# RG-LRU gate matmuls split into four 64x64 array tiles with a half-swapped bank, and half of the weight rounding in that phase moved from ScalarE to GpSimd

A Trainium2 kernel in raw Bass, reviewed for correctness before it was run.

## The reference

~~~python
import math, functools
import jax, jax.numpy as jnp
from jax import lax
import numpy as np
D_MODEL = 1024
BATCH = 1
SEQ = 512
DEPTH = 1
DEC_BATCH = 8
DEC_SEQ = 4
PAST_LEN = 256
PAGE_SIZE = 128
D_RNN = D_MODEL
RNN_BLOCKS = 16
RNN_BLOCK_W = D_RNN // RNN_BLOCKS
CONV_W = 4
LRU_C = 8.0
N_HEADS = 8
HEAD_DIM = 64
ATT_W = N_HEADS * HEAD_DIM
IDX_HEADS = 8
IDX_DIM = 64
TOPK_MAX = 256
QBLOCK = 128
N_BUCKETS = 32
MAX_DISTANCE = 128
D_FF = ((-(-8 * D_MODEL // 3) + 255) // 256) * 256
P_DIM = 256
EPS = 1e-6
IN_WIDTHS = (D_RNN, D_RNN, ATT_W, ATT_W, ATT_W, IDX_HEADS * IDX_DIM, IDX_DIM, IDX_HEADS, D_MODEL, D_MODEL)
D_IN = sum(IN_WIDTHS)
kernel_name = 'hybrid_rglru_dsa_decoder_step'
def _split_points():
    return np.cumsum(np.array(IN_WIDTHS))[:-1].tolist()
def _rmsnorm(x, g):
    xf = x.astype(jnp.float32)
    y = xf * lax.rsqrt(jnp.mean(xf * xf, axis=-1, keepdims=True) + EPS)
    return (y * g.astype(jnp.float32)).astype(x.dtype)
def _causal_conv(x, buf, w, b):
    T = x.shape[1]
    xx = jnp.concatenate([buf.astype(x.dtype), x], axis=1)
    y = b + sum(xx[:, j:j + T] * w[j] for j in range(CONV_W))
    return y, xx[:, T:]
def _rg_lru(x, h0, w_a, b_a, w_x, b_x, lam):
    B, T, _ = x.shape
    xf = x.astype(jnp.float32)
    xb = xf.reshape(B, T, RNN_BLOCKS, RNN_BLOCK_W)
    r = jax.nn.sigmoid(jnp.einsum('btnc,ncd->btnd', xb, w_a.astype(jnp.float32)).reshape(B, T, D_RNN) + b_a.astype(jnp.float32))
    i = jax.nn.sigmoid(jnp.einsum('btnc,ncd->btnd', xb, w_x.astype(jnp.float32)).reshape(B, T, D_RNN) + b_x.astype(jnp.float32))
    log_a = LRU_C * r * jax.nn.log_sigmoid(lam.astype(jnp.float32))
    a = jnp.exp(log_a)
    u = jnp.sqrt(-jnp.expm1(2.0 * log_a)) * (i * xf)
    def step(h, au):
        h = au[0] * h + au[1]
        return h, h
    h_last, hs = lax.scan(step, h0.astype(jnp.float32), (a.swapaxes(0, 1), u.swapaxes(0, 1)))
    return hs.swapaxes(0, 1).astype(x.dtype), h_last
def _rel_bucket(n):
    max_exact = N_BUCKETS // 2
    nf = jnp.maximum(n, 1).astype(jnp.float32)
    large = max_exact + (jnp.log(nf / max_exact) / math.log(MAX_DISTANCE / max_exact) * (N_BUCKETS - max_exact)).astype(jnp.int32)
    large = jnp.minimum(large, N_BUCKETS - 1)
    return jnp.where(n < max_exact, n, large)
def _index_select(iq, iw, ik, q_pos, k_top):
    dots = jnp.einsum('bthd,bsd->bths', iq, ik).astype(jnp.float32) * IDX_DIM ** -0.5
    score = jnp.einsum('bths,bth->bts', jax.nn.relu(dots), iw.astype(jnp.float32))
    L = ik.shape[1]
    causal = jnp.arange(L, dtype=jnp.int32)[None, :] <= q_pos[:, None]
    score = jnp.where(causal[None], score, -jnp.inf)
    _, sel = lax.top_k(score, k_top)
    valid = sel <= q_pos[None, :, None]
    return sel, valid
def _sparse_attend(q, k_sel, v_sel, sel, valid, q_pos, rel_bias):
    logits = jnp.einsum('bthd,btkhd->bthk', q, k_sel).astype(jnp.float32) * HEAD_DIM ** -0.5
    bucket = _rel_bucket(jnp.maximum(q_pos[None, :, None] - sel, 0))
    bias = rel_bias.astype(jnp.float32)[bucket]
    logits = logits + bias.transpose(0, 1, 3, 2)
    logits = jnp.where(valid[:, :, None, :], logits, -jnp.inf)
    p = jax.nn.softmax(logits, axis=-1)
    return jnp.einsum('bthk,btkhd->bthd', p.astype(v_sel.dtype), v_sel)
def _take_rows(rows, idx):
    return jax.vmap(lambda r, i: r[i])(rows, idx)
def _attend_prompt(q, k, v, iq, ik, iw, *, rel_bias):
    B, T = q.shape[:2]
    k_top = min(TOPK_MAX, T // 4)
    nb = T // QBLOCK
    def to_blocks(a):
        return a.reshape((B, nb, QBLOCK) + a.shape[2:]).swapaxes(0, 1)
    def blk(args):
        qb, iqb, iwb, pos = args
        sel, valid = _index_select(iqb, iwb, ik, pos, k_top)
        return _sparse_attend(qb, _take_rows(k, sel), _take_rows(v, sel), sel, valid, pos, rel_bias)
    pos = jnp.arange(T, dtype=jnp.int32).reshape(nb, QBLOCK)
    out = lax.map(blk, (to_blocks(q), to_blocks(iq), to_blocks(iw), pos))
    return out.swapaxes(0, 1).reshape(q.shape)
def _gather_paged(pool, page_table, sel, new_rows):
    B = sel.shape[0]
    past_len = page_table.shape[1] * PAGE_SIZE
    is_past = sel < past_len
    sp = jnp.minimum(sel, past_len - 1)
    phys = jnp.take_along_axis(page_table, (sp // PAGE_SIZE).reshape(B, -1), axis=1).reshape(sel.shape)
    from_pool = pool[phys, sp % PAGE_SIZE].astype(new_rows.dtype)
    from_new = _take_rows(new_rows, jnp.clip(sel - past_len, 0, new_rows.shape[1] - 1))
    mask = is_past.reshape(is_past.shape + (1,) * (from_pool.ndim - 3))
    return jnp.where(mask, from_pool, from_new)
def _attend_sample(q, k, v, iq, ik, iw, *, rel_bias, k_pool, v_pool, ik_pool, page_table):
    B, T = q.shape[:2]
    past_len = page_table.shape[1] * PAGE_SIZE
    k_top = min(TOPK_MAX, (past_len + T) // 4)
    ik_past = ik_pool[page_table].reshape(B, past_len, IDX_DIM).astype(ik.dtype)
    ik_all = jnp.concatenate([ik_past, ik], axis=1)
    pos = past_len + jnp.arange(T, dtype=jnp.int32)
    sel, valid = _index_select(iq, iw, ik_all, pos, k_top)
    k_sel = _gather_paged(k_pool, page_table, sel, k)
    v_sel = _gather_paged(v_pool, page_table, sel, v)
    return _sparse_attend(q, k_sel, v_sel, sel, valid, pos, rel_bias)
def _layer(x, p_l, conv_buf, h0, attend, lw):
    (norm_mix, w_in, conv_w, conv_b, w_rg_a, b_rg_a, w_rg_x, b_rg_x, lam,
     w_rnn_out, w_att_out, w_o, norm_ffn, w_ffn_gate, w_ffn_up, w_ffn_down,
     norm_ple, w_ple_gate, w_ple_proj) = lw
    B, T, _ = x.shape
    h = _rmsnorm(x, norm_mix)
    z = h @ w_in
    xr, gr, q, k, v, iq, ik, iw, ga, gb = jnp.split(z, _split_points(), axis=-1)
    xc, new_buf = _causal_conv(xr, conv_buf, conv_w, conv_b)
    yr, h_last = _rg_lru(xc, h0, w_rg_a, b_rg_a, w_rg_x, b_rg_x, lam)
    branch_a = (yr * jax.nn.gelu(gr)) @ w_rnn_out
    q = q.reshape(B, T, N_HEADS, HEAD_DIM)
    k = k.reshape(B, T, N_HEADS, HEAD_DIM)
    v = v.reshape(B, T, N_HEADS, HEAD_DIM)
    iq = iq.reshape(B, T, IDX_HEADS, IDX_DIM)
    iw = iw * IDX_HEADS ** -0.5
    o = attend(q, k, v, iq, ik, iw)
    branch_b = o.reshape(B, T, ATT_W) @ w_att_out
    x = x + (jax.nn.sigmoid(ga) * branch_a + jax.nn.sigmoid(gb) * branch_b) @ w_o
    h2 = _rmsnorm(x, norm_ffn)
    x = x + (jax.nn.silu(h2 @ w_ffn_gate) * (h2 @ w_ffn_up)) @ w_ffn_down
    h3 = _rmsnorm(x, norm_ple)
    x = x + jax.nn.sigmoid(h3 @ w_ple_gate) * (p_l @ w_ple_proj)
    return x, (k, v, ik, h_last, new_buf)
def setup_inputs(seed: int = 0) -> dict:
    key = jax.random.key(seed)
    ks = jax.random.split(key, 32)
    def nrm(i, shape, scale):
        return scale * jax.random.normal(ks[i], shape, jnp.float32)
    n_pages = PAST_LEN // PAGE_SIZE
    n_used = DEC_BATCH * n_pages
    n_pool = (5 * n_used + 3) // 4
    perm = jax.random.permutation(ks[9], n_pool)
    page_table = perm[:n_used].reshape(DEC_BATCH, n_pages).astype(jnp.int32)
    a_pow = jax.random.uniform(ks[19], (DEPTH, D_RNN), jnp.float32, 0.9, 0.999)
    a_base = a_pow ** (1.0 / LRU_C)
    lru_lambda = jnp.log(a_base) - jnp.log1p(-a_base)
    return {
        'x_prompt': nrm(0, (BATCH, SEQ, D_MODEL), 1.0),
        'x_sample': nrm(1, (DEC_BATCH, DEC_SEQ, D_MODEL), 1.0),
        'p_prompt': nrm(2, (DEPTH, BATCH, SEQ, P_DIM), 1.0),
        'p_sample': nrm(3, (DEPTH, DEC_BATCH, DEC_SEQ, P_DIM), 1.0),
        'cache_k': nrm(4, (DEPTH, n_pool, PAGE_SIZE, N_HEADS, HEAD_DIM), 1.0),
        'cache_v': nrm(5, (DEPTH, n_pool, PAGE_SIZE, N_HEADS, HEAD_DIM), 1.0),
        'cache_idx_k': nrm(6, (DEPTH, n_pool, PAGE_SIZE, IDX_DIM), 1.0),
        'state_rglru_h': nrm(7, (DEPTH, DEC_BATCH, D_RNN), 0.5),
        'state_conv': nrm(8, (DEPTH, DEC_BATCH, CONV_W - 1, D_RNN), 1.0),
        'page_table': page_table,
        'rel_bias': nrm(10, (N_BUCKETS, N_HEADS), 0.5),
        'norm_mix': 1.0 + nrm(11, (DEPTH, D_MODEL), 0.05),
        'w_in': nrm(12, (DEPTH, D_MODEL, D_IN), D_MODEL ** -0.5),
        'conv_w': nrm(13, (DEPTH, CONV_W, D_RNN), CONV_W ** -0.5),
        'conv_b': nrm(14, (DEPTH, D_RNN), 0.01),
        'w_rg_a': nrm(15, (DEPTH, RNN_BLOCKS, RNN_BLOCK_W, RNN_BLOCK_W), RNN_BLOCK_W ** -0.5),
        'b_rg_a': nrm(16, (DEPTH, D_RNN), 0.01),
        'w_rg_x': nrm(17, (DEPTH, RNN_BLOCKS, RNN_BLOCK_W, RNN_BLOCK_W), RNN_BLOCK_W ** -0.5),
        'b_rg_x': nrm(18, (DEPTH, D_RNN), 0.01),
        'lru_lambda': lru_lambda,
        'w_rnn_out': nrm(20, (DEPTH, D_RNN, D_MODEL), D_RNN ** -0.5),
        'w_att_out': nrm(21, (DEPTH, ATT_W, D_MODEL), ATT_W ** -0.5),
        'w_o': nrm(22, (DEPTH, D_MODEL, D_MODEL), D_MODEL ** -0.5),
        'norm_ffn': 1.0 + nrm(23, (DEPTH, D_MODEL), 0.05),
        'w_ffn_gate': nrm(24, (DEPTH, D_MODEL, D_FF), D_MODEL ** -0.5),
        'w_ffn_up': nrm(25, (DEPTH, D_MODEL, D_FF), D_MODEL ** -0.5),
        'w_ffn_down': nrm(26, (DEPTH, D_FF, D_MODEL), D_FF ** -0.5),
        'norm_ple': 1.0 + nrm(27, (DEPTH, D_MODEL), 0.05),
        'w_ple_gate': nrm(28, (DEPTH, D_MODEL, D_MODEL), D_MODEL ** -0.5),
        'w_ple_proj': nrm(29, (DEPTH, P_DIM, D_MODEL), P_DIM ** -0.5),
        'norm_final': 1.0 + nrm(30, (D_MODEL,), 0.05),
    }
def reference(x_prompt, x_sample, p_prompt, p_sample, cache_k, cache_v, cache_idx_k,
              state_rglru_h, state_conv, page_table, rel_bias, norm_mix, w_in, conv_w, conv_b,
              w_rg_a, b_rg_a, w_rg_x, b_rg_x, lru_lambda, w_rnn_out, w_att_out, w_o,
              norm_ffn, w_ffn_gate, w_ffn_up, w_ffn_down, norm_ple, w_ple_gate, w_ple_proj,
              norm_final):
    xp, xs = x_prompt, x_sample
    bp = xp.shape[0]
    attend_p = functools.partial(_attend_prompt, rel_bias=rel_bias)
    new_p, new_s = [], []
    for l in range(DEPTH):
        lw = (norm_mix[l], w_in[l], conv_w[l], conv_b[l], w_rg_a[l], b_rg_a[l], w_rg_x[l],
              b_rg_x[l], lru_lambda[l], w_rnn_out[l], w_att_out[l], w_o[l], norm_ffn[l],
              w_ffn_gate[l], w_ffn_up[l], w_ffn_down[l], norm_ple[l], w_ple_gate[l], w_ple_proj[l])
        zero_buf = jnp.zeros((bp, CONV_W - 1, D_RNN), xp.dtype)
        zero_h = jnp.zeros((bp, D_RNN), jnp.float32)
        xp, sp = _layer(xp, p_prompt[l], zero_buf, zero_h, attend_p, lw)
        attend_s = functools.partial(_attend_sample, rel_bias=rel_bias, k_pool=cache_k[l],
                                     v_pool=cache_v[l], ik_pool=cache_idx_k[l], page_table=page_table)
        xs, ss = _layer(xs, p_sample[l], state_conv[l], state_rglru_h[l], attend_s, lw)
        new_p.append(sp)
        new_s.append(ss)
    y_prompt = _rmsnorm(xp, norm_final)
    y_sample = _rmsnorm(xs, norm_final)
    k_prompt = jnp.stack([s[0] for s in new_p])
    v_prompt = jnp.stack([s[1] for s in new_p])
    idx_k_prompt = jnp.stack([s[2] for s in new_p])
    h_prompt = jnp.stack([s[3] for s in new_p])
    conv_prompt = jnp.stack([s[4] for s in new_p])
    k_sample = jnp.stack([s[0] for s in new_s])
    v_sample = jnp.stack([s[1] for s in new_s])
    idx_k_sample = jnp.stack([s[2] for s in new_s])
    h_sample = jnp.stack([s[3] for s in new_s])
    conv_sample = jnp.stack([s[4] for s in new_s])
    return (y_prompt, y_sample, k_prompt, v_prompt, idx_k_prompt, h_prompt, conv_prompt,
            k_sample, v_sample, idx_k_sample, h_sample, conv_sample)
_drawn_inputs = setup_inputs
def setup_inputs(seed=0):
    import zlib
    import numpy as np
    out = dict(_drawn_inputs(seed))
    spreads = {}
    factors = {'b_rg_a': 24.417, 'b_rg_x': 8.0, 'norm_ple': 7.714}
    for name, (base, spread) in spreads.items():
        noise = np.random.default_rng([zlib.crc32(name.encode()), seed]).standard_normal(out[name].shape)
        drawn = base * np.exp(spread * noise) if base else spread * noise
        out[name] = __import__('jax').numpy.asarray(drawn.astype(out[name].dtype))
    for name, factor in factors.items():
        out[name] = (out[name] * factor).astype(out[name].dtype)
    return out
~~~

## The kernel before

This version passed the check below.

Parts that the change does not touch are left out, as marked.

~~~python
from contextlib import ExitStack
import numpy as np
import concourse.bass as bass
from concourse import mybir
F32 = mybir.dt.float32
F32R = mybir.dt.float32r
I32 = mybir.dt.int32
ALU = mybir.AluOpType
ACT = mybir.ActivationFunctionType
P = 128
D = 1024
DC = D // P
SEQ = 512
NB = 8
NJ = 4
NS = NB * NJ
T = SEQ + NS
HT = T // 2
TT = SEQ // P
NH = 8
HD = 64
ATT = NH * HD
HP = NH // 2
PG = 128
NPG = 2
PAST = NPG * PG
SK = PAST + NS
DFF = 2816
FC = DFF // P
PD = 256
EPS = 1e-6
TOPK_P = SEQ // 4
TOPK_S = (PAST + NJ) // 4
NBUCK = 32
LW = 640
LR = 32
LMAX = 511
MASKED = -3.0e38
TAKEN = -3.4e38
TAKEN_BELOW = -3.3e38
PAD = -3.2e38
OFF = -1.0e30
RING = 4
UC = 8
CW = 4
EXT = CW - 1 + SEQ + NB * (CW - 1 + NJ)
EO = EXT - (CW - 1)
EH = EO // 2
S0 = SEQ + CW - 1
ST = CW - 1 + NJ
FA = 12
FFN_HALVES = ((0, FA), (FA, FC - FA))
R_MIX, R_FFN, R_PLE, R_FIN, R_CW, R_CB, R_BA, R_BX, R_LAM, R_SC, R_SH = 0, 1, 2, 3, 4, 8, 9, 10, 11, 12, 36
NR = 44
C_CP, C_CS, C_HP, C_HS, NC = 0, 3, 27, 28, 36
W_AT = dict(xr=0, gr=D, q=2 * D, k=2 * D + ATT, v=2 * D + 2 * ATT, iq=2 * D + 3 * ATT,
# ... lines 57 to 85 left out
TILES = plan_tiles()
UNITS = [(t, k, u) for t, (_, _, us) in enumerate(TILES) for k, u in enumerate(us)]
FIRST = {}
for _n, (_t, _k, _u) in enumerate(UNITS):
    FIRST.setdefault(TILES[_t][:2] if TILES[_t][0] != "down" else ("down", TILES[_t][1], UNITS[_n][2][1] >= FA), _n)
FIRST_TILE = {}
for _t, (_k, _j, _u) in enumerate(TILES):
    FIRST_TILE.setdefault(_k, _t)
NTH = {}
for _t, (_k, _j, _u) in enumerate(TILES):
    NTH[(_k, _j, _k == "down" and _u[0][1] >= FA)] = _t
LAST_UNIT = {t: n for n, (t, _, _) in enumerate(UNITS)}
STEPS = NH * TT
PAIRS = STEPS // 2
# ... lines 100 to 103 left out
OWN_CHUNK = 6
OROW_CHUNK = 5
# ... lines 106 to 127 left out
AUX = {name: n for n, name in enumerate(plan_aux())}
# ... lines 129 to 136 left out
def hybrid_decoder_step(nc, a, o):
# ... lines 138 to 140 left out
    def place(name, shape, dt=F32, over=None, plus=0):
        size = 4 * int(np.prod(shape[1:]))
        if over is None:
            spot[name] = free[0]
# ... lines 145 to 148 left out
        return nc.alloc_sbuf_tensor_at(name, shape, dt, offset=spot[name])
    wraw = place("wraw", [P, RING, UC, P])
    whi = place("whi", [P, RING, UC, P], F32R)
    wlo = place("wlo", [P, RING, UC, P], F32R)
    h_hi = place("h_hi", [P, DC, T], F32R)
    h_lo = place("h_lo", [P, DC, T], F32R)
    act_hi = place("act_hi", [P, FA, T], F32R)
    act_lo = place("act_lo", [P, FA, T], F32R)
    x = place("x", [P, DC, T])
    qT = place("qT", [P, HP, T])
    kT = place("kT", [P, HP, T])
    vtok = place("vtok", [P, TT, ATT])
    iqT = place("iqT", [P, HP, T])
    ikw = place("ikw", [P, T])
    ik2 = place("ik2", [P, T])
    score = [None] + [place(f"score{i}", [P, P * (i + 1)]) for i in range(1, TT)]
    score_s = place("score_s", [NS, SK + 8])
    mask0 = place("mask0", [P, P])
    ident = place("ident", [P, P])
    ones = place("ones", [P, P])
    prmT = place("prmT", [P, DC, NR])
    iwtok = place("iwtok", [P, TT + 1, NH])
    vtok_s = place("vtok_s", [NS, ATT])
    lru = place("lru", [P, 8, DC])
    stat = place("stat", [P, 64])
    sstat = place("sstat", [P, 8])
    top8 = place("top8", [P, 8])
    pt = place("pt", [1, NB * NPG], I32)
    hmul = [place(f"hmul{i}", [P, T]) for i in range(2)]
    tail = place("tail", [P, 1144])
    nbuf = hmul + [place(f"nbuf{i}", [P, T], F32, "tail", 4 * T * i) for i in range(2)]
    xtok = place("xtok", [P, TT + 1, D], F32, "act_hi")
    lines = place("lines", [NH, LW], F32, "act_hi", 22656)
    idxp = place("idxp", [P, NB * NPG, 2, HD], F32, "act_lo")
    iks = place("iks", [P, NB, PAST], F32, "act_lo", 8192)
    prm = place("prm", [NR, D], F32, "act_lo", 17408)
    onehot = place("onehot", [NBUCK, LW], F32, "act_lo", 21504)
    relb = place("relb", [NBUCK, NH], F32, "act_lo", 24064)
    junk = place("junk", [P, D], F32, "iqT")
    xn = place("xn", [P, TT + 1, D], F32, "qT")
    relu = [place(f"relu{i}", [P, SEQ], F32, "act_lo", 17920 + 2048 * i) for i in range(2)]
    iqbd = place("iqbd", [P, NB, NS], F32, "act_hi")
    rs_s = place("rs_s", [P, 2, SK], F32, "act_hi", 4096)
    sel = place("sel", [NS, 2, P], F32, "act_hi", 6400)
    selT = place("selT", [P, 2, NS], F32, "act_hi", 7424)
    hm = place("hm", [P, NB // 2, NH], F32, "act_hi", 7680)
    iwsc = place("iwsc", [P, NB // 2, NH], F32, "act_hi", 7808)
    iktok = place("iktok", [P, TT + 1, HD + NH], F32, "act_hi", 7936)
    vT = place("vT", [P, HP, T], F32, "x", 4 * T * (DC - HP))
    ktok = [place(f"ktok{i}", [P, ATT], F32, "act_lo", 2048 * i) for i in range(2)]
# ... lines 199 to 233 left out
    psD = nc.alloc_psum_tensor("psD", [P, 4, 512], F32)
    psX = [nc.alloc_psum_tensor(f"psX{i}", [P, 512], F32)[:] for i in range(2)]
    held = nc.alloc_psum_tensor("held", [P, 2, 512], F32)
    psX += [held[:, 0, :], held[:, 1, :]]
    lines_d = nc.dram_tensor("bias_lines", [NH, LR, LW], F32, kind="Internal").ap()
    x_d = nc.dram_tensor("x_saved", [P, DC * T], F32, kind="Internal").ap()
    ctx = ExitStack()
    with ctx:
        def sem(name):
            return ctx.enter_context(nc.semaphore(name))
# ... lines 244 to 284 left out
        def seqs(ap):
            return ap.rearrange("p (b c) -> p b c", c=ST)
        def bank(job):
            return psX[AUX[job] % 2]
        y_order = [(t, 0) for t in range(TT)] + [(t, 1) for t in range(TT)] + [(TT, 0), (TT, 1)]
# ... lines 290 to 298 left out
        def got_tile(eng, t, it=0):
            eng.wait_ge(w_used, LAST_UNIT[t] + 1 + 4 * it)
        def got_job(eng, job):
            eng.wait_ge(aux_done, AUX[job] + 1)
        def read_job(ins, job):
            return ins.then_inc(aux_read[AUX[job] % 2], 1)
        def read_tile(ins, t):
# ... lines 306 to 312 left out
        def all_read(eng, kind, n):
            tile_is_read(eng, kind, n - 2)
            tile_is_read(eng, kind, n - 1)
        def x_is_new(eng, k, c):
            if k == 0:
                tile_is_read(eng, "wo", c)
            elif k == 1:
                tile_is_read(eng, "down", c, True)
            else:
                eng.wait_ge(xn_ok, c + 1)
        U = {k: FIRST[(k, 0)] for k in ("iq", "ik", "q", "k", "v", "xr", "ga", "gb", "wo", "pp", "pg")}
        U["pp2"] = FIRST[("pp", DC // 2)]
        h_last = (0, U["wo"], FIRST[("down", 0, True)])
        start_order = (TT, 0, 1, 2, 3)
        def columns(t):
            return (P * t, P * (t + 1)) if t < TT else (SEQ, T)
        def turned(job, tensor):
            _, t, k = job
            c0, c1 = columns(t)
            src = bank(job)[:, 0:4 * (c1 - c0)].rearrange("p (c s) -> p c s", s=c1 - c0)
            return tensor[:, 4 * k:4 * k + 4, c0:c1], src
        block = ctx.enter_context(nc.Block())
        @block.sync
        def _(sp):
            def load(n, it=0):
                _, _, (w, r0, rc, c0, cc, _, _) = UNITS[n]
                if n >= RING:
                    sp.wait_ge(w_lo, n - RING + 1 + 4 * it)
                columns = slice(c0, c0 + cc) if isinstance(it, int) else bass.ds(c0 + 2 * P * it, cc)
                src = a[w][0, P * r0:P * (r0 + rc), columns].rearrange("(c p) n -> p c n", p=P)
                sp.dma_start(wraw[:, n % RING, 0:rc, 0:cc], src).then_inc(w_loaded[n % RING], 16)
            def pages(dst, pool, b, got):
                for g in range(NPG):
                    page = sp.value_load(pt[0:1, NPG * b + g:NPG * b + g + 1], min_val=0, max_val=n_pool - 1)
                    src = a[pool][0, bass.ds(page, 1)].rearrange("o s h d -> (o s) (h d)")
                    sp.dma_start(dst[:, g, :], src).then_inc(got, 16)
            sp.dma_start(prm[R_MIX:R_MIX + 1, :], a["norm_mix"]).then_inc(gain_in, 16)
            sp.dma_start(xtok[0:NS, TT, :], a["x_sample"].rearrange("b j d -> (b j) d")).then_inc(x_in[TT], 16)
            for t in range(TT):
                sp.dma_start(xtok[:, t, :], a["x_prompt"][0, P * t:P * (t + 1), :]).then_inc(x_in[t], 16)
            load(0)
            load(1)
            for row, name in ((R_FFN, "norm_ffn"), (R_PLE, "norm_ple"), (R_CB, "conv_b"),
# ... lines 356 to 367 left out
            for b in range(NB):
                for g in range(NPG):
                    page = sp.value_load(pt[0:1, NPG * b + g:NPG * b + g + 1], min_val=0, max_val=n_pool - 1)
                    src = a["cache_idx_k"][0, bass.ds(page, 1)].rearrange("o s d -> (o s) d")
                    sp.dma_start(idxp[:, NPG * b + g], src.unsqueeze(1).broadcast_to([PG, 2, HD])).then_inc(idxp_in, 16)
                if b == NB // 2 - 1:
                    load(RING)
# ... lines 375 to 385 left out
            sp.dma_start(o["idx_k_prompt"][0, 0].rearrange("(t p) d -> p t d", p=P),
                         iktok[:, 0:TT, 0:HD]).then_inc(out_done, 16)
            sp.dma_start(o["idx_k_sample"][0].rearrange("b j d -> (b j) d"),
                         iktok[0:NS, TT, 0:HD]).then_inc(out_done, 16)
            for n in range(9, 13):
                load(n)
# ... lines 392 to 403 left out
            for g, w in enumerate(("w_rg_a", "w_rg_x")):
                for h in range(2):
                    sp.dma_start(bd[HD * h:HD * (h + 1), :, g, HD * h:HD * (h + 1)],
                                 a[w][0].rearrange("(c h) k d -> h k c d", h=2)[h]).then_inc(bd_in, 16)
            load(16)
            for t in range(TT + 1):
# ... lines 410 to 469 left out
            for half, (f0, fn) in enumerate(FFN_HALVES):
                while n < FIRST[("gate", f0)]:
                    load(n)
                    n += 1
# ... lines 474 to 481 left out
                rows = P if t < TT else NS
                sp.wait_ge(y_half[0], t + 1)
                sp.wait_ge(y_half[1], t + 1)
                dst = (o["y_prompt"][0, P * t:P * (t + 1), :] if t < TT
                       else o["y_sample"].rearrange("b j d -> (b j) d"))
                sp.dma_start(dst, ytok[0:rows, t, :]).then_inc(out_done, 16)
            sp.wait_ge(out_done, 16 * (2 + TT + 1 + 4 + TT + 1))
            sp.wait_ge(ktok_out[0], 16 * 3)
            sp.wait_ge(ktok_out[1], 16 * 2)
            sp.wait_ge(x_saved, 16)
        @block.scalar
        def _(act):
            sc = nc.scalar
            steps = [0]
            def link(ins):
                steps[0] += 1
                ins.then_inc(act_step, 1)
                act.wait_ge(act_step, steps[0])
            def round_weights(n, it=0):
                if n >= len(UNITS):
                    return
                _, _, (_, _, rc, _, cc, _, _) = UNITS[n]
                act.wait_ge(w_loaded[n % RING], 16 * (n // RING + 1 + it))
                if n >= RING:
                    act.wait_ge(w_used, n - RING + 1 + 4 * it)
                sc.copy(whi[:, n % RING, 0:rc, 0:cc], wraw[:, n % RING, 0:rc, 0:cc]).then_inc(w_hi, 1)
            def root(dst, src, signal):
                sc.activation(dst, src, ACT.Sqrt).then_inc(signal, 1)
            def start_square(i):
                t = start_order[i]
                rows = P if t < TT else NS
                act.wait_ge(x_in[t], 16)
                if i:
                    act.wait_ge(sq_done, i)
                sc.activation(junk[0:rows, :], xtok[0:rows, t, :], ACT.Square,
                              accum_out=stat[0:rows, t:t + 1]).then_inc(sq_done, 1)
            def start_root(i):
                t = start_order[i]
                rows = P if t < TT else NS
                act.wait_ge(rstd_v, i + 1)
                root(stat[0:rows, 16 + t:17 + t], stat[0:rows, 8 + t:9 + t], rstd_a)
            def start_hi(t):
                for k in range(2):
                    got_job(act, ("h", t, k))
                    dst, src = turned(("h", t, k), h_hi)
                    sc.copy(dst, src).then_inc(h0_hi, 1)
            def raw_out(t, k):
                got_job(act, ("x", t, k))
                dst, src = turned(("x", t, k), x)
                read_job(sc.copy(dst, src), ("x", t, k))
            act.wait_ge(pool_const, 1)
            sc.activation(stat[:, 32:33], stat[:, 33:34], ACT.Sqrt)
# ... lines 534 to 556 left out
            def decay_start():
# ... lines 558 to 560 left out
                link(sc.activation(lru[:, 0, :], prmT[:, :, R_LAM], ACT.Abs))
                sc.activation(lru[:, 1, :], lru[:, 0, :], ACT.Exp, scale=-1.0).then_inc(lru_a, 1)
            n = 0
            for t in tiles_of("iq"):
# ... lines 565 to 645 left out
            def sample_out_hi():
                got_job(act, "so")
                sc.copy(act_hi[:, 8:FA, SEQ:T], bank("so")[:, 0:HP * NS].rearrange("p (m t) -> p m t", m=HP))\
                    .then_inc(so_hi, 1)
            def conv_line(c, t):
# ... lines 651 to 659 left out
                        prmT[:, c, R_SC:R_SH].rearrange("p (b i) -> p b i", b=NB)).then_inc(xe_ok, 1)
                sc.copy(xe[s][:, CW - 1:CW - 1 + HT], ps[:, 0, :]).then_inc(xe_ok, 1)
                sc.copy(xe[s][:, CW - 1 + HT:S0], ps[:, 1, 0:SEQ - HT]).then_inc(xe_ok, 1)
                read_tile(sc.copy(seqs(xe[s][:, S0:EXT])[:, :, CW - 1:ST],
                                  ps[:, 1, SEQ - HT:HT].rearrange("p (b j) -> p b j", j=NJ)), t)
                act.wait_ge(xe_ok, 3 * (c + 1))
                tile_is_read(act, "xr", c)
                sc.activation(xc[s][:], xe[s][:, 0:EO], ACT.Identity, scale=prmT[:, c, R_CW:R_CW + 1],
                              bias=prmT[:, c, R_CB:R_CB + 1]).then_inc(tap0, 1)
            def gates(c, which):
                s = c % 2
                if which:
                    pass
                elif c >= 2:
                    act.wait_ge(hs_ok, c - 1)
                elif c == 0:
                    act.wait_ge(lru_v, 1)
                    job_read(act, ("vout", TT))
                else:
                    act.wait_ge(sp_ok, 2)
                for g, dst in (((0, rq[s]), (1, ig[s]))[which],):
                    for k in range(2):
                        job = ("gate", c, g, k)
                        got_job(act, job)
                        read_job(sc.activation(dst[:, EH * k:EH * (k + 1)], bank(job)[:, 0:EH], ACT.Tanh, scale=0.5,
                                               bias=lru[:, 4 + g, c:c + 1]), job)
                    if g == 0:
                        job_read(act, ("gate", c, 0, 0))
                        job_read(act, ("gate", c, 0, 1))
                        if c:
                            act.wait_ge(u_w, c)
                        sc.activation(dec[c // 5][:], rq[s][:], ACT.Exp, scale=lru[:, 6, c:c + 1],
                                      bias=lru[:, 6, c:c + 1]).then_inc(dec_ok, 1)
                        sc.activation(rq[s][:], rq[s][:], ACT.Tanh, scale=lru[:, 3, c:c + 1],
                                      bias=lru[:, 3, c:c + 1]).then_inc(q_lru, 1)
            def gelu_path(c, t):
                got_tile(act, t)
                if c >= 2:
                    act.wait_ge(y_hi, c - 1)
                    act.wait_ge(y_lo, c - 1)
                read_tile(sc.activation(two(hmul[c % 2][:]), acc(t), ACT.Gelu_apprx_tanh), t)
            def lru_root(c):
                act.wait_ge(q_lru, c + 1)
                root(sq[c % 2][:], rq[c % 2][:], sqrt_ok)
            def initial_states(c):
                act.wait_ge(decay_ok, c + 1)
                sc.copy(seqs(rq[c % 2][:, SEQ:EO])[:, :, CW - 2:CW - 1],
                        prmT[:, c, R_SH:NR].rearrange("p (b i) -> p b i", i=1)).then_inc(h0_ok, 1)
            def final_states(c):
                act.wait_ge(hs_ok, c + 1)
                sc.copy(stO[:, c, C_CP:C_CS], xe[c % 2][:, SEQ:S0])
                sc.copy(stO[:, c, C_CS:C_HP].rearrange("p (b i) -> p b i", b=NB),
                        seqs(xe[c % 2][:, S0:EXT])[:, :, NJ:ST])
                sc.copy(stO[:, c, C_HP:C_HS], hs[:, SEQ - 1:SEQ])
                sc.copy(stO[:, c, C_HS:NC].rearrange("p (b i) -> p b i", i=1),
                        seqs(hs[:, SEQ:EO])[:, :, ST - 1:ST]).then_inc(st_ok, 1)
            def y_upper(c):
                act.wait_ge(yt_ok, c + 1)
                if c == 6:
                    act.wait_ge(spv_q, 2)
                sc.copy(act_hi[:, c, :], hmul[c % 2][:]).then_inc(y_hi, 1)
            past_keys(4)
            past_keys(5)
            past_keys(6)
            for tt in range(TT + 1):
                value_rows(tt)
            past_keys(7)
            conv_line(0, NTH[("xr", 0, False)])
            round_weights(n + RING)
            n += 1
            sample_exp(0)
            sample_exp(1)
            for c in range(DC):
                gates(c, 0)
                if c >= 1:
                    final_states(c - 1)
                gates(c, 1)
                if c == 0:
                    sample_turned()
                lru_root(c)
                if c >= 1:
                    y_upper(c - 1)
                if c + 1 < DC:
                    conv_line(c + 1, NTH[("xr", c + 1, False)])
                    round_weights(n + RING)
                    n += 1
                initial_states(c)
                gelu_path(c, NTH[("gr", c, False)])
                round_weights(n + RING)
                n += 1
            final_states(DC - 1)
            sample_out_hi()
            y_upper(DC - 1)
            def attend_exp(s):
                w = P * (block_of(s) + 1)
                job_read(act, ("qk", s))
                sc.activation(pr[s % 3][:, 0:w], pr[s % 3][:, 0:w], ACT.Exp, bias=stat[:, 24 + s % 2:25 + s % 2],
                              scale=-1.0, accum_out=stat[:, 26 + s % 2:27 + s % 2]).then_inc(exp_ok, 1)
            def attend_turned(s):
                w = P * (block_of(s) + 1)
# ... lines 760 to 797 left out
            attend(STEPS)
            def upper(dst, k, hi_ok, scale=1.0):
                sc.activation(dst, hmul[k % 2][:], ACT.Copy, scale=scale).then_inc(hi_ok, 1)
            for j in range(DC):
                gate_tanh(DC + j, FIRST_TILE["gb"] + 2 * j)
# ... lines 803 to 819 left out
            def gained_hi(k, c, row):
                x_is_new(act, k, c)
                if c == 0:
                    act.wait_ge(w_used, h_last[k + 1])
                sc.activation(h_hi[:, c, :], x[:, c, :], ACT.Copy, scale=prmT[:, c, row:row + 1]).then_inc(g_hi, 1)
            def square(k, c):
                x_is_new(act, k, c)
# ... lines 827 to 883 left out
            for j in range(DC):
                tile_is_read(act, "pg", j)
                sc.activation(sg[j % 2][:], sg[j % 2][:], ACT.Tanh, scale=0.5).then_inc(act_ok, 1)
                round_weights(n + RING)
                n += 1
                if j >= 1:
                    square(2, j - 1)
                    sc.activation(pp[:, j - 1, :], x[:, j - 1, :], ACT.Copy,
                                  scale=prmT[:, j - 1, R_FIN:R_FIN + 1]).then_inc(xf_ok, 1)
            square(2, DC - 1)
            sc.activation(pp[:, DC - 1, :], x[:, DC - 1, :], ACT.Copy,
                          scale=prmT[:, DC - 1, R_FIN:R_FIN + 1]).then_inc(xf_ok, 1)
            row_root(3)
            act.wait_ge(fs_a, 3)
            for t in range(TT + 1):
# ... lines 899 to 901 left out
                sc.activation(ytok[0:rows, t, 0:512], y_bank[i][0:rows, :], ACT.Copy,
                              scale=stat[0:rows, 48 + t:49 + t]).then_inc(y_half[0], 1)
        @block.vector
        def _(dve):
# ... lines 906 to 969 left out
            def conv_taps(c):
                s = c % 2
                dve.wait_ge(tap0, c + 1)
                for j in range(1, CW):
# ... lines 974 to 977 left out
                    else:
                        ins.then_inc(xc_ok, 1)
            got_job(dve, "ik")
            kw = HD + NH
# ... lines 982 to 1014 left out
            def softplus_end():
# ... lines 1016 to 1020 left out
                v.tensor_scalar(lru[:, 4, :], prmT[:, :, R_BA], 0.5, None, ALU.mult)
                v.tensor_scalar(lru[:, 5, :], prmT[:, :, R_BX], 0.5, None, ALU.mult).then_inc(lru_v, 1)
            for st in range(NH * (TT - 1)):
                i, h = 1 + st // NH, st % NH
# ... lines 1025 to 1099 left out
            def recurrence(c):
# ... lines 1101 to 1111 left out
                link(v.tensor_scalar(q[:], r[:], -0.5, -1.0, ALU.mult, ALU.add))
                v.memset(seqs(q[:, SEQ:EO])[:, :, 0:CW - 2], 0.0).then_inc(decay_ok, 1)
                v.scalar_tensor_tensor(w[:], r[:], -0.25, w[:], ALU.mult, ALU.mult).then_inc(u_w, 1)
                job_read(dve, ("gate", c, 1, 0))
# ... lines 1116 to 1121 left out
                link(v.memset(seqs(u[:, SEQ:EO])[:, :, 0:CW - 1], 0.0))
                v.memset(seqs(u[:, SEQ:EO])[:, :, CW - 3:CW - 2], 1.0).then_inc(u_ok, 1)
                dve.wait_ge(u_ok, c + 1)
                dve.wait_ge(h0_ok, c + 1)
                v.tensor_tensor_scan(hs[:], q[:], u[:], 0.0, ALU.mult, ALU.add).then_inc(hs_ok, 1)
                dve.wait_ge(hs_ok, c + 1)
            def branch(c):
# ... lines 1129 to 1131 left out
                link(v.tensor_tensor(hmul[s][:, 0:SEQ], hs[:, 0:SEQ], hmul[s][:, 0:SEQ], ALU.mult))
                v.tensor_tensor(y_s, seqs(hs[:, SEQ:EO])[:, :, CW - 1:ST], y_s, ALU.mult).then_inc(yt_ok, 1)
            sample_normal()
            for c in range(DC):
# ... lines 1136 to 1312 left out
            add_square(2, DC - 1)
            row_factor(3)
            for t in range(TT + 1):
                rows = P if t < TT else NS
                i = y_order.index((t, 1))
                dve.wait_ge(y_turned, i + 1)
                v.tensor_scalar(ytok[0:rows, t, 512:D], y_bank[i][0:rows, :], stat[0:rows, 48 + t:49 + t],
                                None, ALU.mult).then_inc(y_half[1], 1)
        @block.gpsimd
        def _(pool):
            g_ = nc.gpsimd
            steps = [0]
            def link(ins):
                steps[0] += 1
                ins.then_inc(pool_step, 1)
                pool.wait_ge(pool_step, steps[0])
            def lower_weights(n, it=0):
                if n >= len(UNITS):
                    return
                _, _, (_, _, rc, _, cc, _, _) = UNITS[n]
                s = n % RING
                pool.wait_ge(w_hi, n + 1 + 4 * it)
                parts = 4 if U["xr"] + RING <= n < U["ga"] + RING else 1
                if n == 0:
                    parts = 4
                for k in range(parts):
                    r0, r1 = rc * k // parts, rc * (k + 1) // parts
                    ins = g_.tensor_tensor(wlo[:, s, r0:r1, 0:cc], wraw[:, s, r0:r1, 0:cc],
                                           whi[:, s, r0:r1, 0:cc].bitcast(F32), ALU.subtract)
                    if n == 0 and k < 3:
                        ins.then_inc(w_first, 1)
                ins.then_inc(w_lo, 1)
            def y_lower(c):
                pool.wait_ge(y_hi, c + 1)
                if c == 0:
                    pool.wait_ge(ktok_out[0], 16 * 3)
                    pool.wait_ge(ktok_out[1], 16 * 2)
                if c == 5:
                    pool.wait_ge(spv_q, 2)
                g_.tensor_tensor(act_lo[:, c, :], hmul[c % 2][:], act_hi[:, c, :].bitcast(F32), ALU.subtract)\
                    .then_inc(y_lo, 1)
            def causal(ap, fill):
                return g_.affine_select(out=ap, in_=ap, compare_op=ALU.is_ge, fill=fill, base=0,
                                        pattern=[[-1, P]], channel_multiplier=1)
            def own_new_keys(ap, fill):
                v = ap.rearrange("p (b j) -> p b j", j=NJ)
                link(g_.affine_select(out=v, in_=v, compare_op=ALU.is_ge, fill=fill, base=0,
                                      pattern=[[-NJ, NB], [-1, NJ]], channel_multiplier=1))
                return g_.affine_select(out=v, in_=v, compare_op=ALU.is_ge, fill=fill, base=NJ - 1,
                                        pattern=[[NJ, NB], [0, NJ]], channel_multiplier=-1)
            link(g_.memset(ident[:], 0.0))
            g_.affine_select(out=ident[:], in_=ident[:], compare_op=ALU.not_equal, fill=1.0, base=0,
                             pattern=[[-1, P]], channel_multiplier=1).then_inc(ident_ok, 1)
            g_.memset(stat[:], 1.0).then_inc(pool_const, 1)
            g_.memset(iwtok[:], 0.0).then_inc(ident_ok, 1)
            link(g_.memset(mask0[:], 0.0))
            link(causal(mask0[:], OFF))
# ... lines 1370 to 1382 left out
            def at_unit(n):
                if n == U["q"] + 1:
                    all_read(pool, "iq", HP)
                    link(g_.memset(iqbd[:], 0.0))
                    for h in range(2):
# ... lines 1388 to 1390 left out
                        for m in range(HP):
                            g_.tensor_copy(dst[:, :, m, :], src[:, :, m, :]).then_inc(iqbd_ok, 1)
                        pool.wait_ge(iqbd_ok, HP * (h + 1))
                if n - U["q"] in range(2, 2 + TT - 1):
                    i = n - U["q"] - 1
                    pool.wait_ge(idx_acc, NH * i)
                    causal(score[i][:, P * i:P * (i + 1)], MASKED).then_inc(masked_in, 1)
                if n == U["xr"] - 1:
                    pool.wait_ge(x_saved, 16)
                    for s in range(2):
                        ins = g_.memset(xe[s][:, 0:CW - 1], 0.0)
# ... lines 1402 to 1405 left out
                if U["ga"] <= n < U["gb"]:
                    for s in (2 * (n - U["ga"]), 2 * (n - U["ga"]) + 1):
                        h, i = head_of(s), block_of(s)
                        w = P * (i + 1)
                        if i == 0:
                            pool.wait_ge(th_in[h % 2], 16 * (P // LR) * (h // 2 + 1))
                        if s == 0:
                            pool.wait_ge(mask_ok, TT)
                        if s >= 2:
                            job_read(pool, ("qk", s - 2))
                        m = mask0 if i == 0 else score[i]
                        g_.tensor_tensor(tm[s % 2][:, 0:w], th[h % 2][:, SEQ - w:SEQ], m[:], ALU.add).then_inc(tm_ok, 1)
                if TILES[UNITS[n][0]][0] == "gr" and TILES[UNITS[n][0]][1] >= 1:
                    y_lower(TILES[UNITS[n][0]][1] - 1)
                lower_weights(n + RING)
                if n == U["q"] + HP:
                    pool.wait_ge(ss_copied, 1)
                    job_read(pool, "sidx")
                    own_new_keys(score_s[:, PAST:SK], MASKED).then_inc(masked_in, 1)
                    pool.wait_ge(masked_in, TT)
                if n == U["q"] + HP + 1:
                    all_read(pool, "q", HP)
                    job_read(pool, ("iks", 3))
                    pool.wait_ge(sdots, 1)
                    link(g_.memset(qbd[:], 0.0))
                    for h in range(2):
                        rows = slice(HD * h, HD * (h + 1))
                        for m in range(HP):
                            c0 = NJ * (2 * m + h)
                            g_.tensor_copy(qbd[rows, m, :, c0:c0 + NJ],
                                           qT[rows, m, SEQ:T].rearrange("p (b j) -> p b j", j=NJ)).then_inc(qbd_ok, 1)
                        pool.wait_ge(qbd_ok, HP * (h + 1))
                    job_read(pool, ("idx", NH * (TT - 1) - 1))
                    g_.memset(bd[:], 0.0).then_inc(bd_zero, 1)
                if n == U["k"] + HP - 1:
                    pool.wait_ge(topk_s_ok, 1)
                    own_new_keys(score_s[:, PAST:SK], OFF).then_inc(mask_ok, 1)
                    pool.wait_ge(mask_ok, 1)
                if n == U["ga"] - 3:
                    for i in range(1, TT):
                        pool.wait_ge(topk_ok, i)
                        causal(score[i][:, P * i:P * (i + 1)], OFF).then_inc(mask_ok, 1)
            n = 0
# ... lines 1449 to 1464 left out
        def _(pe):
            te = nc.tensor
            def start_job(job):
# ... lines 1468 to 1470 left out
                return bank(job)
            def end_job(ins):
                return ins.then_inc(aux_done, 1)
            def turn(out, src):
# ... lines 1475 to 1504 left out
            def run(n, it=0, begin=0, end=UC):
# ... lines 1506 to 1526 left out
                if end >= rc:
                    ins.then_inc(w_used, 1)
            def run_around(n, work):
                half = UNITS[n][2][2] // 2
# ... lines 1531 to 1647 left out
            def past_logits(g4):
# ... lines 1649 to 1656 left out
                for m in range(HP):
                    for r in range(4):
                        rows = slice(NS * r, NS * r + NS)
                        ins = te.matmul(psX[2 + g4][rows, 0:PAST], qbd[:, m, 4 * g4 + r, :], kts[r][:, m, :],
                                        start=(m == 0), stop=(m == HP - 1), tile_position=(0, NS * r))
                ins.then_inc(slogit_q, 1)
            def k_rows_first():
# ... lines 1664 to 1667 left out
            run_around(U["v"] + 1, lambda: rows_out("kout", kT, 2))
            rows_out("kout", kT, 3)
            def k_rows_last():
                rows_out("kout", kT, TT)
                past_turn(0)
            def first_logits():
                past_logits(0)
                past_turn(4)
            run_around(U["v"] + 2, k_rows_last)
            past_turn(1)
            run_around(U["v"] + 3, lambda: past_turn(2))
            past_turn(3)
            run_around(U["xr"], first_logits)
            past_turn(5)
            past_turn(6)
            all_read(pe, "v", HP)
            for t in range(TT + 1):
                rows_out("vout", vT, t)
            past_turn(7)
            past_logits(1)
            def gate_sums(c, g):
                for k in range(2):
                    b = start_job(("gate", c, g, k))
                    if g == 0 and k == 0:
                        pe.wait_ge(xc_ok, c + 1)
                        if c == 0:
                            pe.wait_ge(bd_in, 64)
                    end_job(te.matmul(b[:, 0:EH], bd[:, c, g, :], xc[c % 2][:, EH * k:EH * (k + 1)],
                                      start=True, stop=True))
            def new_values(g):
                te.matmul(psX[2 + g][:], ptn[:, g, :], vtok_s[:], start=True, stop=False)
            def past_values(g):
                for r in range(4):
                    pe.wait_ge(vpg_in[r], 16 * NPG * (g + 1))
                for k in range(NPG):
                    for r in range(4):
                        rows = slice(NS * r, NS * (r + 1))
                        ins = te.matmul(psX[2 + g][rows, :], pts[:, k, g, rows], vpg[r][:, k, :], start=False,
                                        stop=(k == NPG - 1), tile_position=(0, NS * r))
                ins.then_inc(spv_q, 1)
            def sample_gather():
                b = start_job("so")
                pe.wait_ge(own_ok, 2)
                for m in range(HP):
                    for g in range(2):
                        ins = te.matmul(b[:, NS * m:NS * (m + 1)], own[g][:, P * m:P * (m + 1)], selT2[:, g, :],
                                        start=(g == 0), stop=(g == 1))
                end_job(ins)
            pe.wait_ge(mask_ok, 1)
            for g in range(2):
                b = start_job(("smask", g))
                end_job(te.matmul(b[:, 0:SK], sel[:, g, :], score_s[:, 0:SK], start=True, stop=True))
            def sample_turns():
                b = start_job("spt")
                pe.wait_ge(sp_ok, 2)
                for kk in range(NPG):
                    for g in range(2):
                        ins = turn(b[:, P * (2 * kk + g):P * (2 * kk + g + 1)], ps_s[:, g, PG * kk:PG * (kk + 1)])
                end_job(ins)
                b = start_job("spn")
                for g in range(2):
# ... lines 1729 to 1873 left out
_INS = ["x_prompt", "x_sample", "p_prompt", "p_sample", "cache_k", "cache_v", "cache_idx_k", "state_rglru_h",
# ... lines 1875 to 1877 left out
_OUTS = [("y_prompt", (1, SEQ, D)), ("y_sample", (NB, NJ, D)), ("k_prompt", (1, 1, SEQ, NH, HD)),
# ... lines 1879 to 1881 left out
def kernel(**inputs):
# ... lines 1883 to 1890 left out
    for name, array in held.items():
        arrays[f"in_{name}"] = array
        ins[name] = nc.dram_tensor(f"in_{name}", array.shape, _mybir.dt.from_np(array.dtype),
                                   kind="ExternalInput").ap()
    for name, shape in _OUTS:
        outs[name] = nc.dram_tensor(f"out_{name}", shape, _mybir.dt.float32, kind="ExternalOutput").ap()
# ... lines 1897 to 1900 left out
~~~

## The change

The gate weights are block-diagonal with 64-wide blocks, so a full 128x128 matmul spends half the array on zeros. Each gate product now runs as four 64x64 matmuls on the four corners of the array: the second column half is written with its two blocks exchanged across partitions, and ScalarE puts them back during the Tanh, with a matching `crossed` bias. To relieve ScalarE in the same phase, every second weight unit is rounded into `whi` by GpSimd, just before GpSimd forms that unit's `wlo`.

~~~diff
--- before.py
+++ after.py
@@ -171,8 +171,9 @@
     vtok_s = place("vtok_s", [NS, ATT])
     lru = place("lru", [P, 8, DC])
     stat = place("stat", [P, 64])
     sstat = place("sstat", [P, 8])
+    crossed = place("crossed", [P, 2, DC])
     top8 = place("top8", [P, 8])
     pt = place("pt", [1, NB * NPG], I32)
     hmul = [place(f"hmul{i}", [P, T]) for i in range(2)]
     tail = place("tail", [P, 1144])
@@ -330,8 +331,10 @@
             _, t, k = job
             c0, c1 = columns(t)
             src = bank(job)[:, 0:4 * (c1 - c0)].rearrange("p (c s) -> p c s", s=c1 - c0)
             return tensor[:, 4 * k:4 * k + 4, c0:c1], src
+        def rounded_on_pool(n):
+            return isinstance(n, int) and U["xr"] + RING <= n < U["ga"] + 2 and n % 2 == 0
         block = ctx.enter_context(nc.Block())
         @block.sync
         def _(sp):
             def load(n, it=0):
@@ -499,8 +502,12 @@
                 act.wait_ge(act_step, steps[0])
             def round_weights(n, it=0):
                 if n >= len(UNITS):
                     return
+                if rounded_on_pool(n):
+                    return
+                if rounded_on_pool(n - 1):
+                    act.wait_ge(w_hi, n)
                 _, _, (_, _, rc, _, cc, _, _) = UNITS[n]
                 act.wait_ge(w_loaded[n % RING], 16 * (n // RING + 1 + it))
                 if n >= RING:
                     act.wait_ge(w_used, n - RING + 1 + 4 * it)
@@ -677,13 +684,18 @@
                     job_read(act, ("vout", TT))
                 else:
                     act.wait_ge(sp_ok, 2)
                 for g, dst in (((0, rq[s]), (1, ig[s]))[which],):
-                    for k in range(2):
-                        job = ("gate", c, g, k)
-                        got_job(act, job)
-                        read_job(sc.activation(dst[:, EH * k:EH * (k + 1)], bank(job)[:, 0:EH], ACT.Tanh, scale=0.5,
-                                               bias=lru[:, 4 + g, c:c + 1]), job)
+                    job = ("gate", c, g, 0)
+                    got_job(act, job)
+                    read_job(sc.activation(dst[:, 0:EH], bank(job)[:, 0:EH], ACT.Tanh, scale=0.5,
+                                           bias=lru[:, 4 + g, c:c + 1]), job)
+                    job = ("gate", c, g, 1)
+                    got_job(act, job)
+                    for i, j in ((0, HD), (HD, 0)):
+                        ins = sc.activation(dst[i:i + HD, EH:EO], bank(job)[j:j + HD, 0:EH], ACT.Tanh, scale=0.5,
+                                            bias=crossed[j:j + HD, g, c:c + 1])
+                    read_job(ins, job)
                     if g == 0:
                         job_read(act, ("gate", c, 0, 0))
                         job_read(act, ("gate", c, 0, 1))
                         if c:
@@ -728,8 +740,11 @@
             round_weights(n + RING)
             n += 1
             sample_exp(0)
             sample_exp(1)
+            act.wait_ge(lru_v, 1)
+            sc.copy(crossed[HD:P, :, :], lru[0:HD, 4:6, :])
+            link(sc.copy(crossed[0:HD, :, :], lru[HD:P, 4:6, :]))
             for c in range(DC):
                 gates(c, 0)
                 if c >= 1:
                     final_states(c - 1)
@@ -1330,8 +1345,15 @@
                 if n >= len(UNITS):
                     return
                 _, _, (_, _, rc, _, cc, _, _) = UNITS[n]
                 s = n % RING
+                if rounded_on_pool(n):
+                    pool.wait_ge(w_loaded[s], 16 * (n // RING + 1))
+                    pool.wait_ge(w_used, n - RING + 1)
+                    for k in range(4):
+                        r0, r1 = rc * k // 4, rc * (k + 1) // 4
+                        ins = g_.tensor_copy(whi[:, s, r0:r1, 0:cc], wraw[:, s, r0:r1, 0:cc])
+                    ins.then_inc(w_hi, 1)
                 pool.wait_ge(w_hi, n + 1 + 4 * it)
                 parts = 4 if U["xr"] + RING <= n < U["ga"] + RING else 1
                 if n == 0:
                     parts = 4
@@ -1685,16 +1707,20 @@
                 rows_out("vout", vT, t)
             past_turn(7)
             past_logits(1)
             def gate_sums(c, g):
+                b = [start_job(("gate", c, g, k)) for k in range(2)]
+                if g == 0:
+                    pe.wait_ge(xc_ok, c + 1)
+                    if c == 0:
+                        pe.wait_ge(bd_in, 64)
                 for k in range(2):
-                    b = start_job(("gate", c, g, k))
-                    if g == 0 and k == 0:
-                        pe.wait_ge(xc_ok, c + 1)
-                        if c == 0:
-                            pe.wait_ge(bd_in, 64)
-                    end_job(te.matmul(b[:, 0:EH], bd[:, c, g, :], xc[c % 2][:, EH * k:EH * (k + 1)],
-                                      start=True, stop=True))
+                    for h in range(2):
+                        i, j = HD * h, HD * (h ^ k)
+                        ins = te.matmul(b[k][j:j + HD, 0:EH], bd[i:i + HD, c, g, i:i + HD],
+                                        xc[c % 2][i:i + HD, EH * k:EH * (k + 1)], start=True, stop=True,
+                                        tile_position=(i, j))
+                    end_job(ins)
             def new_values(g):
                 te.matmul(psX[2 + g][:], ptn[:, g, :], vtok_s[:], start=True, stop=False)
             def past_values(g):
                 for r in range(4):
~~~

## The check

The check is the build for the chip, then a run in the instruction-level simulator with its race detector on. The run must end, and the outputs must be finite and agree with the reference within bounds. The ways it can end:

A. it passes
B. a data race: two accesses to the same memory (SBUF, PSUM or DRAM) that nothing orders, a PSUM bank conflict among them
C. a semaphore race: a wait that different increments can meet, or an increment or clear that is not ordered with a wait and can change what the wait sees
D. deadlock or hang: instructions wait on each other for ever, whether the build finds the cycle, the simulator stops, or the run times out
E. NaN or inf turns up in an output or on the way
F. wrong values: finite, but they differ from the reference by more than the check allows
G. a read of memory that was never written or still holds another tile's data, or an access out of bounds
H. the build refuses the kernel: no space, an operand or instruction that the hardware rules do not allow, or a check of the builder such as low-precision accumulation
I. the chip stops the program with an error

## The review, before the run

**`w_hi`, now incremented by two engines (highest risk).** The tile widths and the visible `load(16)` suggest xr starts at unit 17 and ga at 33. `rounded_on_pool` then covers even units 22 to 34.
- Before GpSimd increments for even n, its `lower_weights(n-1)` has already waited `w_hi >= n`.
- Before ScalarE increments for n+1, `act.wait_ge(w_hi, n)` inside `round_weights(n+1)` demands n+1.
- The increments therefore form one chain, and a count of n+1 still means units 0..n are rounded. The last handover is unit 34 to 35, covered because `rounded_on_pool(34)` is true.
- The skipped ScalarE calls return early while `n += 1` still runs, so each unit is rounded exactly once.
- The loop form with `4 * it` steps by `2 * P` columns, which fits the FFN and lies outside this range.

**`whi` / `wraw` slots.** GpSimd waits `w_loaded[s]` at `16 * (n // RING + 1)` and `w_used >= n - RING + 1`, the same guards ScalarE had. The DMA refill waits `w_lo`, which comes after both GpSimd reads of `wraw`. GpSimd's own read of `whi` waits `w_hi >= n + 1`, which only its own last copy can satisfy. Four copies with one increment follow the existing `lower_weights` pattern.

**New ScalarE-to-GpSimd wait, checked for a cycle.** GpSimd can stall in `y_lower(j-1)` at unit gr j. That needs `y_upper(j-1)`, which ScalarE issues in trip c=j before `conv_line(j+1)`. ScalarE waits for the next GpSimd rounding only after `gelu_path(j+1)`, in trip j+1. For j=1, rounding 26 follows `y_lower(0)` and is awaited after `gelu_path(2)`, while `y_upper(0)` is in trip 1. The `topk_ok` block at unit `U["ga"] - 3` comes after `lower_weights(34)`. No cycle.

**PSUM banks of the gate jobs.** `end_job` order must match AUX, so k=0 and k=1 are consecutive and use different `psX` banks. Taking both `start_job` waits first only requires the preceding job to be read earlier. For g=1 that should be (c,0,1), which ScalarE reads before it asks for (c,1,0).
- Writes: k=0 uses tiles (0,0) and (64,64); k=1 uses (0,64) and (64,0).
- Within one bank the two row tiles write partitions 0–63 and 64–127, so no bank × quadrant is shared. The Trainium skill's PSUM page gives bank × quadrant as the collision unit and the extent of a start flag's clear.
- Both matmuls use `start=True` on disjoint quadrants, and all 128 rows are written.
- One increment on the second matmul is enough, because matmuls finish in program order (the Trainium skill, TensorE page).

**Layout.** For k=1, block i=0 lands at rows 64..127. The Tanh loop with (i,j)=(0,64) reads rows 64..127 into `dst[0:64]`. The bias `crossed[64:128]` holds `lru[0:64, 4:6, :]`, the bias of block 0. The other half is symmetric. The bias and the PSUM input start at the same partition. Columns: EO=568, EH=284, within a bank. `bd[i:i+HD, c, g, i:i+HD]` is exactly the loaded block, so dropping the zero products does not alter the sums materially.

**`crossed`.** It is written after `act.wait_ge(lru_v, 1)`, the wait gates(0) already performed at practically the same place. `link` orders the copies before the first use. `read_job` remains one increment per job, so `aux_read` counts hold.

**SBUF space.** The visible non-overlaid tensors sum to 212768 bytes per partition before and 212832 after, against about 208 KiB. That leaves almost nothing. Later tensors move by 64 bytes, and overlays are placed relative to their parent.

**Numerics.** `tensor_copy` from F32 to F32R on GpSimd must round as ScalarE's copy does. GpSimd already produces F32R `wlo`, and `wlo` is the residual of whatever was stored in `whi`.

Least trusted place: the shared `w_hi` chain, then the thin SBUF margin.

A 0.82, B 0.04, C 0.03, D 0.03, E 0.01, F 0.03, G 0.01, H 0.03, I 0.00

Forecast: A

## The result

The version passed the check. It also gave the right result on a Trainium2 chip.

## An earlier try

An earlier version of this change failed with a semaphore race:

~~~text
SemaphoreRace: Activation (I-1660) increments semaphore 104:w_hi from 23 to 24 and is not ordered after Pool (I-4634)'s wait for it >= 23, which can be met by Pool (I-4632) (incremented it to 23) and also by this update: on hardware the wait may pass after either.
~~~

From that version to this one:

~~~diff
--- before.py
+++ after.py
@@ -499,18 +499,20 @@
             def link(ins):
                 steps[0] += 1
                 ins.then_inc(act_step, 1)
                 act.wait_ge(act_step, steps[0])
             def round_weights(n, it=0):
                 if n >= len(UNITS):
                     return
                 if rounded_on_pool(n):
                     return
+                if rounded_on_pool(n - 1):
+                    act.wait_ge(w_hi, n)
                 _, _, (_, _, rc, _, cc, _, _) = UNITS[n]
                 act.wait_ge(w_loaded[n % RING], 16 * (n // RING + 1 + it))
                 if n >= RING:
                     act.wait_ge(w_used, n - RING + 1 + 4 * it)
                 sc.copy(whi[:, n % RING, 0:rc, 0:cc], wraw[:, n % RING, 0:rc, 0:cc]).then_inc(w_hi, 1)
             def root(dst, src, signal):
                 sc.activation(dst, src, ACT.Sqrt).then_inc(signal, 1)
             def start_square(i):
                 t = start_order[i]
~~~

## Which parts matter

Each of these was run through the same check:

- the change without its part at lines 503 to 503 (from `_, _, (_, _, rc, _, cc, _, _) = UNITS[n]`) of the kernel before: failed with a data race ("RaceCondition: Single-core race (core 0) / READ(wraw_49) without proper synchronization with prior op WRITE(wraw_49) that updates w_loaded2 to 112, but this READ only waited on w_loaded2 >= 96. The prior op is SDMA packets on HWDGE queue of SP (qSPDynamicHW) engines 0,1,2,3,4,5,6,7,8,9,10,11,12,13,14,15 (#135 on engine 0). / Prior Instruction I-866 :  SP DMACopy wait:S[w_lo]>=23 out=[dt.float32@wraw_49_set+2048:[[4096, 128], [128, 8], [1, 128]]] in=[dt.float32@in_w_in_set+640:[[6216, 128], [795648, 8], [1, 128]]] queue=qSPDynamicHW mode=Copy oob_is_err=T")
- the change without its part at lines 732 to 732 (from `for c in range(DC):`) of the kernel before: read memory that it had not written, or went out of bounds ("RuntimeError: Attempt to read data for sbuf tensor crossed_76 (id: 33) accessed memory that's uninitialized")
- the change without its part at lines 1334 to 1696 (from `pool.wait_ge(w_hi, n + 1 + 4 * it)`) of the kernel before: deadlocked ("DeadlockException: Deadlock detected! / simulate(): machine quiescent with 26 timeline(s) still parked — deadlock: /   core 0 I-1660: parked on SemWait { wait: SyncWait { sync_type: semaphore, id: 104, ant_name: Some("w_hi"), wait_mode: sem_ge_imm, wait_value: Some(23), wait_reg: None }, receive_overhead_ns: 4 }")

## Why

**The shared count `w_hi`.** Two engines now raise one semaphore and each of its counts is waited for, so every increment must come after the one before it. For an even unit n, GpSimd has passed `pool.wait_ge(w_hi, n + 1 + 4 * it)` for unit n-1 before it rounds n. For the odd unit that follows, ScalarE executes `if rounded_on_pool(n - 1):` / `act.wait_ge(w_hi, n)` before its copy.

The earlier try lacked those two lines and failed. In its message ScalarE takes `w_hi` from 23 to 24, which is the rounding of unit 23. GpSimd's wait for 23 is the one for unit 22. If ScalarE ran first, its increment could bring the count to 23 while GpSimd's copies of unit 22 were still unfinished. Adding the wait is the whole printed difference, and the version then passed.

**One rounder per unit.** The early `return` keeps ScalarE from rounding GpSimd's units as well. The run without this part, which also loses the new wait, raced on `wraw`.
- The counts name the place: slot 2 with `w_loaded2 >= 96` is 16 * (22 // 4 + 1), so unit 22.
- The write that brings it to 112 is the load of unit 26, which waits `w_lo` >= 23.
- With both engines rounding unit 22, `w_lo` can reach 23 without covering both reads.

The message does not name the reader's engine. ScalarE's extra copy fits, because GpSimd's reads precede its own `w_lo` increment in its stream.

**The moved increment must exist.** The run without the part at lines 1334 to 1696 deadlocked.
- In ScalarE's stream, `round_weights(22)` returns, and `round_weights(23)` then waits for 23. Its own increment for unit 23 stands after that wait.
- In GpSimd's stream, `lower_weights(21)` is followed by `lower_weights(22)`, which also waits for 23 because its copies are gone.
- Units 0 to 21 supply only 22. ScalarE therefore waits for an increment that no stream holds, and the printed park on `wait_value: Some(23)` agrees.

**Slots.** GpSimd's copies wait for `w_loaded[s]` and for `pool.wait_ge(w_used, n - RING + 1)`, the guards ScalarE used. Dropping only one of these waits was not run.

**`crossed`.** The swapped Tanh takes its bias from this tensor, and the two copies before the channel loop are its only writers in the change. Without them the run stopped on an uninitialised read of `crossed`. The `link` on the second copy orders both before the first gate.

**Gate banks.** For k = 1, `j = HD * (h ^ k)` sends block 0 to rows 64–127 and block 1 to rows 0–63. ScalarE reads `bank(job)[j:j + HD, 0:EH]` into `dst[i:i + HD, EH:EO]`, which undoes the exchange. The bias at `crossed[j:j + HD, ...]` comes from the opposite half of `lru`, so it belongs to the block being read. Within one bank the two row tiles write different 64-partition halves, so they share no quadrant. Using `lru[j:j + HD, ...]` there would give each half of the channels the other half's bias in those columns; this was not run.

**What the evidence does not settle.** No run leaves out the gate matmuls alone, or the Tanh change alone. The run at lines 1334 to 1696 spans both the GpSimd rounding and the matmuls, and its stop on `w_hi` says nothing about the tiles. Their correctness rests on the passing runs and on the indices. The contents of `start_job` and of the tensor engine's weight waits are left out above.

## On a chip

This version also gave the right result on a Trainium2 chip, so the GpSimd rounding into `whi` and the four-corner matmuls are not left to the simulator alone. A right result on a chip does not by itself prove ordering; that rests on the waits in the code and on the race detector, whose message for the earlier try describes a fault that hardware may or may not show.

## The review in hindsight

The forecast was right, and the deciding step was in its first part, on `w_hi`: "Before ScalarE increments for n+1, `act.wait_ge(w_hi, n)` inside `round_weights(n+1)` demands n+1." That names the line whose absence made the earlier try fail. The review also checked both directions of the handover and the last one, unit 34 to 35.

Its unit numbers were inferred from tile widths, and the tool messages bear them out. The failing counts fall on units 22 and 23. The load of unit 26 reads `in_w_in` at column 640, which is xr tile 5. In ScalarE's order of xr and gr lines that is the tenth unit of the phase, so the phase starts at unit 17.

The cycle check was sound as well. It placed GpSimd's stall in `y_lower`, the `y_upper` that releases it, and ScalarE's new wait in their trips. The statement that `w_hi >= n + 1` is one "which only its own last copy can satisfy" is true only because of the ScalarE wait, and the review had established that just above. No real flaw is visible.

## What to carry to other kernels

When part of a producer's work moves to a second engine, both raise the same semaphore and every intermediate count is waited for, check each handover in both directions: every increment must wait until the other engine's previous increment has landed, or a wait for an intermediate count can be met by the wrong one. Check also that the old producer skips exactly the units the new one takes. Here a unit done twice raced on the staging buffer, and a unit done by nobody deadlocked. A new per-partition operand such as a swapped bias needs its writer ordered before the first trip that reads it.
